# A change to a kernel

A Trainium2 kernel in Tile. Each change is traced through the code before it is run; then its result is given, and at the end why.

## The inputs

From the reference program:

~~~python
D_MODEL = 1024
BATCH = 1
SEQ = 1024
DEPTH = 2
MEM_LEN = 256
Q_BLOCK = 128
MAX_GROUPS = 8
N_BRANCHES = 4
BRANCH_WIDTH = 256
MLA_HEADS = 4
MLA_NOPE = 64
MLA_ROPE = 32
MLA_V = 64
MLA_Q_RANK = 384
MLA_KV_RANK = 256
ROPE_THETA = 10000.0
SB_HEADS = 4
SB_HEAD_DIM = 64
FOX_HEADS = 4
FOX_HEAD_DIM = 64
MEM_HEADS = 4
MEM_HEAD_DIM = 64
MERGE_RANK = 128
RMS_EPS = 1e-6
LN_EPS = 1e-5
DEEPNORM_ALPHA = (2 * DEPTH) ** 0.25
DEEPNORM_BETA = (8 * DEPTH) ** -0.25
IN_SPLITS = (
    MLA_Q_RANK,
    MLA_KV_RANK,
    MLA_ROPE,
    3 * SB_HEADS * SB_HEAD_DIM,
    3 * FOX_HEADS * FOX_HEAD_DIM,
    FOX_HEADS,
    MEM_HEADS * MEM_HEAD_DIM,
    N_BRANCHES * BRANCH_WIDTH,
    MERGE_RANK,
)
IN_WIDTH = sum(IN_SPLITS)
kernel_name = "hybrid_mla_stickbreak_fox_memory_deepnorm"
_drawn_inputs = setup_inputs
def setup_inputs(seed: int = 0) -> dict:
    key = jax.random.key(seed)
    ks = jax.random.split(key, 16)
    f32 = jnp.float32
    def nrm(k, shape, scale):
        return jax.random.normal(k, shape, f32) * scale
    x = nrm(ks[0], (BATCH, SEQ, D_MODEL), 1.0)
    mem = nrm(ks[1], (BATCH, MEM_LEN, D_MODEL), 1.0)
    offsets = jax.random.randint(ks[2], (BATCH, 1), 0, 4096, dtype=jnp.int32)
    positions = (jnp.arange(SEQ, dtype=jnp.int32)[None, :] + offsets).astype(jnp.int32)
    w_in = nrm(ks[3], (DEPTH, D_MODEL, IN_WIDTH), D_MODEL ** -0.5)
    mla_q_norm = 1.0 + nrm(ks[4], (DEPTH, MLA_Q_RANK), 0.02)
    mla_w_qb = nrm(ks[5], (DEPTH, MLA_Q_RANK, MLA_HEADS * (MLA_NOPE + MLA_ROPE)), MLA_Q_RANK ** -0.5)
    mla_kv_norm = 1.0 + nrm(ks[6], (DEPTH, MLA_KV_RANK), 0.02)
    mla_w_kvb = nrm(ks[7], (DEPTH, MLA_KV_RANK, MLA_HEADS * (MLA_NOPE + MLA_V)), MLA_KV_RANK ** -0.5)
    fox_forget_bias = jax.random.uniform(ks[8], (DEPTH, FOX_HEADS), f32, 1.0, 4.0)
    w_mem_kv = nrm(ks[9], (DEPTH, D_MODEL, 2 * MEM_HEADS * MEM_HEAD_DIM), D_MODEL ** -0.5)
    w_merge_up = nrm(ks[10], (DEPTH, MERGE_RANK, N_BRANCHES * D_MODEL), MERGE_RANK ** -0.5)
    w_branch = nrm(ks[11], (DEPTH, N_BRANCHES, BRANCH_WIDTH, D_MODEL), BRANCH_WIDTH ** -0.5 * DEEPNORM_BETA)
    w_out = nrm(ks[12], (DEPTH, D_MODEL, D_MODEL), D_MODEL ** -0.5 * DEEPNORM_BETA)
    ln_gain = 1.0 + nrm(ks[13], (DEPTH, D_MODEL), 0.02)
    ln_bias = nrm(ks[14], (DEPTH, D_MODEL), 0.02)
    return {"x": x, "mem": mem, "positions": positions, "w_in": w_in,
            "mla_q_norm": mla_q_norm, "mla_w_qb": mla_w_qb,
            "mla_kv_norm": mla_kv_norm, "mla_w_kvb": mla_w_kvb,
            "fox_forget_bias": fox_forget_bias, "w_mem_kv": w_mem_kv,
            "w_merge_up": w_merge_up, "w_branch": w_branch, "w_out": w_out,
            "ln_gain": ln_gain, "ln_bias": ln_bias}
def setup_inputs(seed=0):
    import zlib
    import numpy as np
    out = dict(_drawn_inputs(seed))
    spreads = {}
    factors = {'mem': 7.113,
     'mla_q_norm': 8.0,
     'mla_w_qb': 6.643,
     'mla_kv_norm': 8.0,
     'mla_w_kvb': 5.13,
     'fox_forget_bias': 4.014,
     'w_mem_kv': 6.679}
    for name, (base, spread) in spreads.items():
        noise = np.random.default_rng([zlib.crc32(name.encode()), seed]).standard_normal(out[name].shape)
        drawn = base * np.exp(spread * noise) if base else spread * noise
        out[name] = __import__('jax').numpy.asarray(drawn.astype(out[name].dtype))
    for name, factor in factors.items():
        out[name] = (out[name] * factor).astype(out[name].dtype)
    return out
~~~

## The kernel

This version passes the check below. Parts that the changes do not touch are left out, as marked.

~~~python
import itertools
from contextlib import ExitStack
import numpy as np
import concourse.bass as bass
import concourse.tile as tile
from concourse import mybir
from concourse._compat import with_exitstack
from concourse.masks import make_identity
F32 = mybir.dt.float32
F32R = mybir.dt.float32r
I32 = mybir.dt.int32
AF = mybir.ActivationFunctionType
ALU = mybir.AluOpType
AX = mybir.AxisListType
PSUM = bass.MemoryType.PSUM
DRAM = bass.MemoryType.DRAM
P = 128
D = 1024
S = 1024
DEPTH = 2
AHEAD = 2
LAG = 2
WARM = 8
MG_EARLY = 26
MG_FROM = 20
MG_EVERY = 4
CQ_STEPS = 1
QPE_STEPS = 3
MG_LATE = 16
Q_ORDER = (3, 0, 2, 1)
NB = S // P
KT = D // P
MEM = 256
QR, KVR, ROPE = 384, 256, 32
HALF = 512
BIG = float(2.0**100)
ALPHA = float((2 * DEPTH) ** 0.25)
# ... lines 38 to 45 left out
TWO_PI = 2.0 * np.pi
ALL = slice(0, P)
def two_pi_parts():
    parts, rest = [], TWO_PI
    for bits in (8, 9, 10):
        e = int(np.floor(np.log2(rest)))
        q = 2.0 ** (e - bits + 1)
        c = np.floor(rest / q) * q
        parts.append(float(c))
        rest -= c
    parts.append(float(np.float32(rest)))
    return parts
@with_exitstack
def decoder_trunk(ctx: ExitStack, tc: tile.TileContext, x, x_t, mem_t, positions, w_a, w_s, mla_q_norm, mla_w_qb,
# ... lines 60 to 63 left out
    cp = ctx.enter_context(tc.tile_pool(name="cp", bufs=1))
    up = ctx.enter_context(tc.tile_pool(name="up", bufs=64))
    wp = ctx.enter_context(tc.tile_pool(name="wp", bufs=5))
    rp = ctx.enter_context(tc.tile_pool(name="rp", bufs=3))
    hp = ctx.enter_context(tc.tile_pool(name="hp", bufs=4))
    tp = ctx.enter_context(tc.tile_pool(name="tp", bufs=2))
    sp = ctx.enter_context(tc.tile_pool(name="sp", bufs=8))
    pst = ctx.enter_context(tc.tile_pool(name="pst", bufs=2, space=PSUM))
    psj = ctx.enter_context(tc.tile_pool(name="psj", bufs=4, space=PSUM))
    psy = ctx.enter_context(tc.tile_pool(name="psy", bufs=2, space=PSUM))
    dp = ctx.enter_context(tc.tile_pool(name="dp", bufs=1, space=DRAM))
    uid = [0]
    def nm(s):
        uid[0] += 1
        return f"{s}_{uid[0]}"
    def U(s, dt=F32R):
        return up.tile([P, HALF], dt, tag="U", name=nm(s))
    def W(s, w=S):
        if w <= HALF:
            return U(s, F32)[:, :w]
        return wp.tile([P, S], F32, tag="W", name=nm(s))[:, :w]
    def K(s, w=S):
        if w <= HALF:
            return U(s, F32)[:, :w]
        return wp.tile([P, S], F32, tag="K", name=nm(s), bufs=2)[:, :w]
    def TMP(s="tmp"):
        return tp.tile([P, HALF], F32, tag="tmp", name=nm(s))
    def SM(s, n=1):
        return sp.tile([P, 16], F32, tag="sm", name=nm(s))[:, :n]
    def PJ(s="pj"):
        return psj.tile([P, HALF], F32, tag="pj", name=nm(s))
    def PT(s="pt"):
        return pst.tile([P, HALF], F32, tag="pt", name=nm(s))
    def PY(s):
        return psy.tile([P, HALF], F32, tag="y", name=nm(s))
    def PS(s="sc"):
        return psj.tile([P, HALF], F32, tag="pj", name=nm(s))
    def f(ap):
        return ap.bitcast(F32)
    table_load = [None]
    table_users = []
    def after(later, earlier):
        tc.add_manual_dep(later.ins, earlier.ins.name,
                          mybir.DependencyInfo(mybir.DependencyClass.NoSync, mybir.DependencyReason.DATA), reason="table")
    def tfn(*args, **kw):
        i = act.activation(*args, **kw)
        if table_load[0] is not None:
            after(i, table_load[0])
        table_users.append(i)
    table_name = [None]
    def table(name):
        if name == table_name[0]:
            return
        table_name[0] = name
        i = act.preload_act_table_set(name)
        for u in table_users:
            after(i, u)
        table_users.clear()
        table_load[0] = i
    def split_evac(src, h, l, scale=None):
        if scale is None:
            act.copy(h, src)
            return dve.tensor_tensor(l, src, f(h), ALU.subtract)
        else:
            act.activation(h, src, AF.Copy, scale=scale)
            dve.scalar_tensor_tensor(l, src, scale, f(h), ALU.mult, ALU.subtract)
    hold = [None, None]
    def split_pool(src, h, l):
        i = pool.tensor_scalar(h, src, 1.0, 1.0, ALU.mult, ALU.mult)
        if hold[0] is not None:
            after(i, hold[0])
        pool.tensor_tensor(l, src, f(h), ALU.subtract)
    ident_f = TMP("ident_f")[:, :P]
    make_identity(nc, ident_f)
    ident_r = cp.tile([P, P], F32R, name="ident_r")
    act.copy(ident_r, ident_f)
    ident = f(ident_r)
    mask = cp.tile([P, HALF], F32, name="mask")
    pool.memset(mask, 0.0)
    pool.affine_select(mask[:, HALF - P:], mask[:, HALF - P:], [[-1, P]], ALU.is_ge, -BIG, base=0, channel_multiplier=1)
    unseen = cp.tile([P, S], mybir.dt.bfloat16, name="unseen")
    dve.memset(unseen, 0.0)
    pool.affine_select(unseen[:, S - P:], unseen[:, S - P:], [[-1, P]], ALU.is_gt, 1.0, base=0, channel_multiplier=1)
    ones = cp.tile([P, P], F32, name="ones")
    pool.memset(ones, 1.0)
    tri = cp.tile([P, P], F32, name="tri")
    pool.affine_select(tri, ones, [[1, P]], ALU.is_ge, 0.0, base=0, channel_multiplier=-1)
    zero = unseen[:, :HALF]
    ps = psy.tile([P, HALF], F32, tag="y", name="warm")
    for _ in range(WARM):
        pe.matmul(ps, zero[:, :P], zero, start=True, stop=True)
    xs = dp.tile([S, D], F32, name="xs")
    ckv_d = dp.tile([S, KVR], F32, name="ckv_d")
    cq_d = dp.tile([QR, S], F32, name="cq_d")
    y_d = dp.tile([2 * KVR, S], F32, name="y_d")
    gt_d = dp.tile([KVR, S], F32, name="gt_d")
    c_d = dp.tile([4, S], F32, name="c_d")
    def rsqrt(dst, m, n):
        t = SM("rs_t", n)
        tfn(t, m, AF.Ln)
        tfn(dst, t, AF.Exp, scale=-0.5)
        dve.tensor_tensor(t, dst, dst, ALU.mult)
        dve.tensor_tensor(t, t, m, ALU.mult)
        dve.tensor_scalar(t, t, -0.5, 1.5, ALU.mult, ALU.add)
        dve.tensor_tensor(dst, dst, t, ALU.mult)
    xT = {}
    last_load = [None]
    def transpose_x(half, tiles, apart=False):
        for k in range(KT):
            ps = PT("xtp") if k % 2 else PJ("xtp")
            for t in range(4):
                pe.transpose(ps[:, t * P:(t + 1) * P], tiles[t][k], ident)
            h, l = U("xTh"), U("xTl")
            if apart:
# ... lines 178 to 180 left out
                pool.tensor_tensor(l, raw, f(h), ALU.subtract)
            else:
                split_evac(ps, h, l)
            xT[(k, half)] = (h, l)
            yield
    def wload(n):
        raw = rp.tile([P, HALF], F32, tag="wr", name=nm("wr"))
        i = nc.sync.dma_start(raw, w_s[n])
        if n < 4:
            after(i, last_load[0])
        wh = hp.tile([P, HALF], F32R, tag="wh", name=nm("wh"))
        wl = hp.tile([P, HALF], F32R, tag="wl", name=nm("wl"))
        split_pool(raw, wh, wl)
        return [(wh, wl, c) for c in range(0, HALF, P)]
    def wload_o(src, k, col, tag, home):
        raw = rp.tile([P, HALF], F32, tag="wr", name=nm("wr"))
        nc.sync.dma_start(raw, src[k * P:(k + 1) * P, col * HALF:(col + 1) * HALF])
        if home != "U":
            t = wp.tile([P, 2, HALF], F32R, tag=home, name=nm(tag), bufs=5 if home == "W" else 2)
            h, l = t[:, 0], t[:, 1]
        else:
            h, l = U(tag + "h"), U(tag + "l")
        split_pool(raw, h, l)
        return h, l
    def passes(ps, stat, mov, nk):
        for k in range(nk):
            (ah, al), (bh, bl) = stat[k], mov[k]
            pe.matmul(ps, ah, bh, start=k == 0, stop=False)
            pe.matmul(ps, ah, bl, start=False, stop=False)
            pe.matmul(ps, al, bh, start=False, stop=k == nk - 1)
            yield
    pending = []
    class Stream:
        def __init__(self):
            self.next = 0
            self.blocks = []
        def pull(self, ahead=8):
            while len(self.blocks) < ahead and self.next < w_s.shape[0]:
                self.blocks += wload(self.next)
                self.next += 1
        def take(self, n, ahead=8):
            self.pull(n)
            r, self.blocks = self.blocks[:n], self.blocks[n:]
            self.pull(ahead)
            return [(wh[:, c:c + P], wl[:, c:c + P]) for wh, wl, c in r]
        def take_two(self):
            self.pull(2)
            (wh, wl, c), self.blocks = self.blocks[0], self.blocks[2:]
            self.pull()
            return wh[:, c:c + 2 * P], wl[:, c:c + 2 * P]
    st = Stream()
    def xmov(half):
        return [xT[(k, half)] for k in range(KT)]
    def proj(evac):
        w = st.take(KT)
        for half in range(2):
            ps = PJ()
            yield from passes(ps, w, xmov(half), KT)
            evac(ps, half)
    def two_halves():
        return [None, None], [None, None]
    def stack_pair(dst, scale, copies_first=False):
        def evac(ps, half):
            a, b = U("opA"), U("opB")
            def lead(t, r0):
                act.activation(t[r0:r0 + 64, :], ps[r0:r0 + 64, :], AF.Copy, scale=scale)
            def rest(t, r0):
                lo = 64 - r0
                dve.scalar_tensor_tensor(t[lo:lo + 64, :], ps[r0:r0 + 64, :], scale, f(t[r0:r0 + 64, :]),
                                         ALU.mult, ALU.subtract)
            if copies_first:
# ... lines 252 to 254 left out
                rest(b, 64)
            else:
                lead(a, 0)
                rest(a, 0)
# ... lines 259 to 278 left out
    def pair_qkv(op, scale):
        op["q"], op["k"] = two_halves(), two_halves()
        yield from proj(stack_pair(op["q"], scale))
        yield from proj(stack_pair(op["k"], 1.0))
        vT = [None, None]
        def evac(ps, half):
            vT[half] = U("vT", F32)
            act.copy(vT[half], ps)
        yield from proj(evac)
        op["v"] = v_from_T(vT, NB)
        yield
    def swapped(q, head, qg):
        s2 = tp.tile([P, 256], F32R, tag="s2", name=nm("s2"), bufs=3)
        src = q[head][qg // 2][:, (qg % 2) * 256:(qg % 2) * 256 + 256]
        nc.sync.dma_start(f(s2[0:64, :]), f(src[64:128, :]))
        nc.sync.dma_start(f(s2[64:128, :]), f(src[0:64, :]))
        return s2
    class Unit:
        def __init__(self, op, head, qg, kind, aux=None):
            self.op, self.head, self.qg, self.kind, self.aux = op, head, qg, kind, aux
            self.p = []
        def prep(self):
            self.s2 = swapped(self.op["q"], self.head, self.qg)
            if self.kind == "fox":
                self.aux()
        def qk(self, o, i, kk, c0, n):
            op, h, qg = self.op, self.head, self.qg
            c = (qg % 2) * 256 + i * P
            mla = self.kind == "mla"
            pe.matmul(o, op["q"][h][qg // 2][:, c:c + P], kk, start=True, stop=False)
            pe.matmul(o, self.s2[:, i * P:(i + 1) * P], kk, start=False, stop=not mla)
            if mla:
                pe.matmul(o, op["qpe"][h][qg // 2][:, c:c + P], op["kpe"][c0 // HALF][:, :n], start=False, stop=True)
        def scores(self):
            op, h = self.op, self.head
            if self.kind == "mem":
# ... lines 315 to 319 left out
                mx = SM("mx", 2)
                dve.tensor_reduce(mx, v3, AX.X, ALU.max, negate=True)
                p = W("p", HALF)
                sm = SM("sm", 2)
# ... lines 324 to 332 left out
            for i in range(2):
                qb = 2 * self.qg + i
                w = (qb + 1) * P
                if self.kind == "sb":
                    bt, kt = W("bt", w), K("kt", w)
                else:
                    p = (K if i and self.kind == "mla" else W)("p", w)
                    bias = None
                    mx, sm = SM("mx", 2), SM("sm")
# ... lines 342 to 346 left out
                for c0 in range(0, w, HALF):
# ... lines 348 to 352 left out
                    if self.kind == "sb":
                        tfn(kt[:, c], ps, AF.Sigmoid, scale=-1.0)
                        tfn(bt[:, c], ps, AF.Sigmoid)
                        if c0 + n == w:
                            pool.affine_select(bt[:, w - P:], bt[:, w - P:], [[-1, P]], ALU.is_gt, 0.0, base=0, channel_multiplier=1)
                    else:
                        if bias is not None:
                            b = bias[:, c]
                        elif c0 + n == w:
                            b = mask[:, HALF - n:]
                        else:
                            b = mask[:, 0:1].broadcast_to((P, n))
                        dve.tensor_tensor_reduce(out=p[:, c], in0=ps, in1=b, scale=-1.0,
                                                 scalar=mx[:, 0:1] if c0 else 3.0e38, op0=ALU.add, op1=ALU.min,
                                                 accum_out=mx[:, 1:2] if c0 else mx[:, 0:1])
                if self.kind == "sb":
                    dve.tensor_tensor_scan(kt[:, ::-1], kt[:, ::-1], unseen[:, S - w:][:, ::-1], 1.0, ALU.mult, ALU.max)
                    dve.tensor_tensor(bt[:, :w - 1], bt[:, :w - 1], kt[:, 1:], ALU.mult)
                    self.p.append(bt)
                    continue
                mx = mx[:, 1:2] if w > HALF else mx[:, 0:1]
                tfn(p, p, AF.Exp, bias=mx, scale=-1.0, accum_out=sm)
                dve.reciprocal(sm, sm)
                pool.tensor_scalar(p, p, sm, 1.0, ALU.mult, ALU.mult)
                self.p.append(p)
        def chunks(self):
            if self.kind == "mem":
                return [[(0, 0, 0), (1, 1, 0)]]
            g = self.qg
            return [[(2 * j, 0, 0), (2 * j + 1, 1, 0)] for j in range(g)] + [[(2 * g, 1, 0), (2 * g + 1, 0, 1)]]
        def values(self):
            chs = self.chunks()
            for j, ch in enumerate(chs):
                pt = PT()
                lo = HALF
                for b, s, q0 in ch:
                    for i in range(q0, 2):
                        c = s * 256 + i * P
                        lo = min(lo, c)
                        pe.transpose(pt[:, c:c + P], self.p[i][:, b * P:(b + 1) * P], ident)
                ph = tp.tile([P, HALF], F32R, tag="ph", name=nm("ph"), bufs=LAG + 1)
                pl = tp.tile([P, HALF], F32R, tag="pl", name=nm("pl"), bufs=LAG + 1)
                split_evac(pt[:, lo:], ph[:, lo:], pl[:, lo:])
                yield
                products.append((self, j, len(chs), ch, ph, pl))
                if len(products) > LAG:
                    product()
                    yield
        def add_heads(self):
            y = self.y
            if self.op["y"][self.qg // 2] is None:
                self.op["y"][self.qg // 2] = U("y", F32)
            yt = self.op["y"][self.qg // 2]
            c = (self.qg % 2) * 256
            r0 = 64 * self.head
            t = TMP("yc")
            act.copy(t[r0:r0 + 64, :256], y[64 - r0:128 - r0, :])
            dve.tensor_tensor(yt[r0:r0 + 64, c:c + 256], y[r0:r0 + 64, :], t[r0:r0 + 64, :256], ALU.add)
    products = []
    def product():
        u, j, n_ch, ch, ph, pl = products.pop(0)
        if j == 0:
            u.y = psy.tile([P, HALF], F32, tag="y", name=nm("y"))[:, :256]
        seq = [(b, s, q0, ph) for b, s, q0 in ch] + [(b, s, q0, pl) for b, s, q0 in reversed(ch)]
        for n, (b, s, q0, src) in enumerate(seq):
            pe.matmul(u.y[:, q0 * P:256], u.op["v"][b][:, u.head, :], src[:, s * 256 + q0 * P:s * 256 + 256],
                      start=j == 0 and n == 0, stop=j == n_ch - 1 and n == len(seq) - 1)
        if j == n_ch - 1:
            u.add_heads()
    def chain(*gens):
        for g in gens:
            yield from g
    def weave(main, side, every, finish=True):
        for n, _ in enumerate(main):
            yield
            if n % every == every - 1:
                next(side, None)
        yield from side if finish else ()
    def drain(g):
        for _ in g:
            pass
    def steps(g, n):
        for _ in range(n):
            if next(g, 0) == 0:
                return
    flight = []
    def finish(filler, every):
        while flight:
            for _ in flight.pop(0).values():
                steps(filler, every)
        while products:
            product()
            steps(filler, every)
        drain(filler)
    def run(units, filler, total, rest=True):
        order = list(units)
        gaps = sum(len(u.chunks()) * 2 + (1 if u.kind == "mem" else 2 + 2 * (u.qg // 2)) for u in units)
        done = [0, 0]
        def gap():
            done[0] += 1
            want = done[0] * total // gaps
            steps(filler, want - done[1])
            done[1] = want
        for i, u in enumerate(order):
            if i == 0:
                u.prep()
            if i + 1 < len(order):
                order[i + 1].prep()
            for _ in u.scores():
                gap()
            flight.append(u)
            if len(flight) > AHEAD:
                for _ in flight.pop(0).values():
                    gap()
        if rest:
            drain(filler)
    def load_x(half, k):
        raw = U("xr", F32)
        last_load[0] = nc.sync.dma_start(raw, x_t[k * P:(k + 1) * P, half * HALF:(half + 1) * HALF])
        return raw
    def split_x(half, k, raw):
        h, l = U("xTh"), U("xTl")
        xT[(k, half)] = (h, l)
        return split_evac(raw, h, l)
    wA = []
    wA_raw = []
    def load_wA(layer, k0, k1):
        for k in range(k0, k1):
            raw = U("wAr", F32)[:, :292]
            nc.sync.dma_start(raw, w_a[layer, k * P:(k + 1) * P, :])
            wA_raw.append(raw)
    def split_wA(n=KT):
        while wA_raw and n:
            n -= 1
            raw = wA_raw.pop(0)
            wh, wl = U("wAh")[:, :292], U("wAl")[:, :292]
            act.copy(wh, raw)
            i = pool.tensor_tensor(wl, raw, f(wh), ALU.subtract)
            wA.append((wh, wl))
        return i
    x_raw = {}
    for k in range(KT):
        x_raw[(k, 0)] = load_x(0, k)
        load_wA(0, k, k + 1)
    for k in range(KT):
        split_x(0, k, x_raw.pop((k, 0)))
        hold[0] = split_wA(1)
    for k in range(KT):
        x_raw[(k, 1)] = load_x(1, k)
    def split_late():
        for k in range(KT):
            hold[1] = split_x(1, k, x_raw.pop((k, 1)))
            yield
    late_x = [split_late]
    pos_i = cp.tile([P, NB], I32, name="pos_i")
    after(nc.sync.dma_start(pos_i, positions.rearrange("o (b p) -> p (o b)", p=P), allow_slow_non_contiguous=True), last_load[0])
    pos_f = cp.tile([P, NB], F32, name="pos_f")
    inv = cp.tile([P, 16], F32, name="inv")
    freqs = (10000.0 ** (-np.arange(0, ROPE, 2, dtype=np.float64) / ROPE)).astype(np.float32)
    for j in range(16):
        pool.memset(inv[:, j:j + 1], float(freqs[j]))
    cosT = cp.tile([P, NB, 16], F32, name="cosT")
    sinT = cp.tile([P, NB, 16], F32, name="sinT")
    def angles():
        after(dve.tensor_copy(pos_f, pos_i), hold[1])
        ang = up.tile([P, NB, 16], F32, tag="U", name="ang")
        turns = up.tile([P, NB, 16], F32, tag="U", name="turns")
        for b in range(NB):
            dve.tensor_scalar(ang[:, b, :], inv, pos_f[:, b:b + 1], 1.0, ALU.mult, ALU.mult)
        parts = two_pi_parts()
        magic = float(1.5 * 2.0**23)
        for dst, shift in ((sinT, 0.0), (cosT, 0.25)):
            dve.tensor_scalar(turns, ang, float(1.0 / TWO_PI), shift, ALU.mult, ALU.add)
            dve.tensor_scalar(turns, turns, magic, 1.0, ALU.add, ALU.mult)
            dve.tensor_scalar(turns, turns, -magic, 1.0, ALU.add, ALU.mult)
            prev = ang
            for c in parts:
                dve.scalar_tensor_tensor(dst, turns, -c, prev, ALU.mult, ALU.add)
                prev = dst
# ... lines 532 to 535 left out
    for layer in range(DEPTH):
        last_layer = layer == DEPTH - 1
        xsrc = x[0] if layer == 0 else xs
        if layer:
            load_wA(layer, 4, KT)
            split_wA()
        st.pull()
        ckv = [U("ckv", F32).rearrange("p (b c) -> p b c", b=2) for _ in range(4)]
        kpn = tp.tile([P, NB, ROPE], F32, tag="kpn", name=nm("kpn"), bufs=1)
        fn = tp.tile([P, NB, 4], F32, tag="fn", name=nm("fn"), bufs=1)
        ssk = SM("ssk", NB)
        for b in range(NB):
            if b == 4:
                drain(late_x.pop()())
            ps = PJ("pA")
            toks = [tuple(t[:, (b % 4) * P:(b % 4) * P + P] for t in xT[(k, b // 4)]) for k in range(KT)]
            drain(passes(ps[:, :292], toks, wA, KT))
            act.copy(ckv[b // 2][:, b % 2, :], ps[:, :256])
            dve.tensor_copy(kpn[:, b, :], ps[:, 256:288])
# ... lines 555 to 563 left out
        fb = tp.tile([P, 4], F32, tag="fb", name=nm("fb"), bufs=1)
# ... lines 565 to 567 left out
        lf = tp.tile([P, NB, 4], F32, tag="lf", name=nm("lf"), bufs=1)
# ... lines 569 to 574 left out
        lff = lf.rearrange("p b h -> p (b h)")
        pe.matmul(ps[:, 0:32], tri, lff, start=True, stop=True)
        pe.matmul(ps[:, 64:96], ones, lff, start=True, stop=True)
        c_nat = tp.tile([P, 4, NB], F32, tag="cn", name=nm("cn"), bufs=1)
        pre = tp.tile([P, NB, 4], F32, tag="pre", name=nm("pre"), bufs=1)
# ... lines 580 to 597 left out
        rot = tp.tile([P, NB, ROPE], F32, tag="rot", name=nm("rot"), bufs=1)
        rt2 = tp.tile([P, NB, 16], F32, tag="rt2", name=nm("rt2"), bufs=1)
        def rope(dst, src, cs, sn, t, mul):
            x1, x2 = src[..., 0:16], src[..., 16:32]
            mul(dst[..., 0:16], x1, cs, ALU.mult)
            mul(t, x2, sn, ALU.mult)
            mul(dst[..., 0:16], dst[..., 0:16], t, ALU.subtract)
            mul(dst[..., 16:32], x1, sn, ALU.mult)
            mul(t, x2, cs, ALU.mult)
            mul(dst[..., 16:32], dst[..., 16:32], t, ALU.add)
        rope(rot, kpn, cosT, sinT, rt2, pool.tensor_tensor)
        def ckb_for(hg):
            t = K("ckb")
            nc.sync.dma_start(t, c_d[hg].partition_broadcast(P))
            return t
        def fox_units(op, pair):
            us = []
            for h in range(2):
                cell = []
                def aux(h=h, cell=cell):
                    if not cell:
                        cell.append(ckb_for(2 * pair + h))
                    return cell[0], c_nat, 2 * pair + h
                us += [Unit(op, h, g, "fox", aux) for g in Q_ORDER]
            return us
        def new_op():
            return {"y": [None, None]}
        def units(op, kind):
            return [Unit(op, h, g, kind) for h in range(2) for g in Q_ORDER]
        ys = {}
# ... lines 628 to 630 left out
        def evac_mr(ps, half):
            h, l = U("mrh"), U("mrl")
            split_evac(ps, h, l)
            mr[half] = (h, l)
        gq = tp.tile([P, 3], F32, tag="gq", name=nm("gq"), bufs=1)
        gk = tp.tile([P, 2], F32, tag="gk", name=nm("gk"), bufs=1)
        for g, src in ((gq, mla_q_norm), (gk, mla_kv_norm)):
            after(nc.sync.dma_start(g, src[layer].rearrange("(k p) -> p k", p=P), allow_slow_non_contiguous=True), last_load[0])
        sq = [None, None]
        rq = tp.tile([P, NB], F32, tag="rq", name=nm("rq"), bufs=1)
        def cq_proj():
            for i in range(3):
                def evac(ps, half):
                    t = U("cq", F32)
                    act.copy(t, ps)
                    nc.sync.dma_start(cq_d[i * P:(i + 1) * P, half * HALF:(half + 1) * HALF], t)
                    if i == 0:
                        sq[half] = U("sq", F32)
                        pool.tensor_tensor(sq[half], t, t, ALU.mult)
                    else:
                        q2 = TMP("q2")
                        pool.tensor_tensor(q2, t, t, ALU.mult)
                        pool.tensor_tensor(sq[half], sq[half], q2, ALU.add)
                yield from proj(evac)
        def cq_norm():
            ss = SM("ssq", NB)
            ps = PT("ssp")
            for b in range(NB):
                pe.matmul(ps[:, 2 * b:2 * b + 1], sq[b // 4][:, (b % 4) * P:(b % 4) * P + P], ones[:, 0:1], start=True, stop=True)
                yield
            dve.tensor_scalar(ss, ps[:, 0:16].rearrange("p (b t) -> p b t", t=2)[:, :, 0], 1.0 / QR, 1e-6, ALU.mult, ALU.add)
            yield
            rsqrt(rq, ss, NB)
            yield
# ... lines 665 to 667 left out
        def load_mem():
            for k0 in range(0, KT, 2):
                raw = U("memr", F32).rearrange("p (k c) -> p k c", k=2)
                nc.sync.dma_start(raw, mem_t[k0 * P:(k0 + 2) * P, :].rearrange("(k p) c -> p k c", p=P))
                mem_raws.append(raw)
        def split_mem():
            for raw in mem_raws:
                h, l = U("memh"), U("meml")
                split_evac(raw.rearrange("p k c -> p (k c)"), h, l)
                for k in range(2):
                    memT.append((h[:, k * 256:(k + 1) * 256], l[:, k * 256:(k + 1) * 256]))
                yield
            mem_raws.clear()
        def mem_k(pair):
            w = st.take(KT)
            ps = PJ("mk")
            yield from passes(ps[:, :MEM], w, memT, KT)
            a = U("mk")
            ks = (a[:, 0:MEM], a[:, MEM:])
            for t, r0 in zip(ks, (0, 64)):
                act.copy(t[r0:r0 + 64, :], ps[r0:r0 + 64, :MEM])
            for t, r0 in zip(ks, (0, 64)):
                lo = 64 - r0
                dve.tensor_tensor(t[lo:lo + 64, :], ps[r0:r0 + 64, :MEM], f(t[r0:r0 + 64, :]), ALU.subtract)
            mo[pair]["k"] = ks
        def mem_v():
            pss = [PJ("mv")[:, :256] for _ in range(2)]
            for k in range(KT):
                wh, wl = st.take_two()
                for b in range(2):
                    th, tl = (m[:, b * P:(b + 1) * P] for m in memT[k])
                    pe.matmul(pss[b], th, wh, start=k == 0, stop=False)
                    pe.matmul(pss[b], tl, wh, start=False, stop=False)
                    pe.matmul(pss[b], th, wl, start=False, stop=k == KT - 1)
                yield
            for pair in range(2):
# ... lines 704 to 712 left out
        def gate_evac(n, pair):
            def evac(ps, half):
# ... lines 715 to 717 left out
                if (n, pair) in ys:
                    y = ys[(n, pair)][half]
                    pool.tensor_tensor(y, y, t, ALU.mult)
                    if n != 2:
                        r = (0 if n == 1 else KVR) + pair * P
                        nc.sync.dma_start(y_d[r:r + P, half * HALF:(half + 1) * HALF], y)
                        ys[(n, pair)][half] = None
                else:
                    nc.sync.dma_start(gt_d[pair * P:(pair + 1) * P, half * HALF:(half + 1) * HALF], t)
            return evac
        def gate(n, pair):
            yield from proj(gate_evac(n, pair))
        drain(pair_qkv(fox[0], SC64))
        fox[0].update(new_op())
        ys[(2, 0)] = fox[0]["y"]
        run(fox_units(fox[0], 0), pair_qkv(fox[1], SC64), 49)
        fox[1].update(new_op())
        ys[(2, 1)] = fox[1]["y"]
        run(fox_units(fox[1], 1), pair_qkv(sb[0], SC64), 49)
        sb[0].update(new_op())
        ys[(1, 0)] = sb[0]["y"]
        table("sigmoid_and_others")
        cqs = cq_proj()
        run(units(sb[0], "sb"), chain(pair_qkv(sb[1], SC64), itertools.islice(cqs, 2 * KT)), 65)
        sb[1].update(new_op())
        ys[(1, 1)] = sb[1]["y"]
        for pair in range(2):
            mo[pair]["q"] = two_halves()
        run(units(sb[1], "sb"), chain(cqs, proj(evac_mr), gate(2, 0)), 64)
        table("natural_log_exp_and_others")
        load_mem()
# ... lines 749 to 752 left out
        for pair in range(2):
            mo[pair].update(new_op())
        run(units(mo[0], "mem") + units(mo[1], "mem"), chain(proj(stack_pair(mo[1]["q"], SC64)), mem_k(1), gate(2, 1), gate(1, 0), gate(1, 1)), 72)
        for pair in range(2):
            ys[(3, pair)] = mo[pair]["y"]
        finish(chain(gate(0, 0), gate(0, 1)), 2)
        wkv_h, wkv_l = [], []
        for k in range(2):
            raw = rp.tile([P, HALF], F32, tag="wr", name=nm("wr"))
# ... lines 762 to 773 left out
        t4k = wp.tile([P, NB, 4, ROPE], F32R, tag="W", name=nm("t4"))
# ... lines 775 to 779 left out
        def mla_ckvT():
# ... lines 781 to 790 left out
            for half in range(2):
# ... lines 792 to 797 left out
                yield
        ml = [{"q": two_halves(), "k": two_halves(), "v": []} for _ in range(2)]
        def wsl(h, l, n, c0):
            return [(h[k][:, c0:c0 + P], l[k][:, c0:c0 + P]) for k in range(n)]
        def mla_k(pair):
            for half in range(2):
                ps = PJ()
                yield from passes(ps, wsl(wkv_h, wkv_l, 2, pair * P), [ckvT[(k, half)] for k in range(2)], 2)
                stack_pair(ml[pair]["k"], 1.0, True)(ps, half)
        def mla_v(half):
            for b in range(0, 4, 2):
# ... lines 809 to 818 left out
                for t, src in ts:
                    dve.tensor_tensor(t[:, :, 64:128], src, f(t[:, :, 0:64]), ALU.subtract)
                    for pair in range(2):
                        ml[pair]["v"].append(t[:, 2 * pair:2 * pair + 2])
                yield
        qpe = [[None, None] for _ in range(4)]
# ... lines 825 to 827 left out
        def load_cq(half):
            for k in range(3):
                t = U("cq", F32)
                nc.sync.dma_start(t, cq_d[k * P:(k + 1) * P, half * HALF:(half + 1) * HALF])
                cq_raw[half].append(t)
        def split_cq(half):
            ps = PT("rqb")
            for b in range(4):
                c = 4 * half + b
                pe.transpose(ps[:, b * P:(b + 1) * P], rq[:, c:c + 1].broadcast_to((P, P)), ident)
            for t in cq_raw[half]:
                dve.tensor_tensor(t, t, ps, ALU.mult)
                h, l = U("cqh"), U("cql")
                k = len(cqT[half])
                split_evac(t, h, l, gq[:, k:k + 1])
                cqT[half].append((h, l))
                yield CQ_STEPS
            cq_raw[half].clear()
        wq_h, wq_l = [], []
        def load_wq():
            for k in range(3):
                raw = rp.tile([P, HALF], F32, tag="wr", name=nm("wr"))
                nc.sync.dma_start(raw[:, :384], mla_w_qb[layer, k * P:(k + 1) * P, :])
                h, l = U("wqh"), U("wql")
                sv = raw[:, :384].rearrange("p (h c) -> p h c", h=4)
                for c0, c1, d0 in ((0, 64, 0), (64, 96, 256)):
                    n = 4 * (c1 - c0)
                    hv, lv = (t[:, d0:d0 + n].rearrange("p (h c) -> p h c", h=4) for t in (h, l))
                    split_pool(sv[:, :, c0:c1], hv, lv)
                wq_h.append(h)
                wq_l.append(l)
        def mla_q(half):
            for pair in range(2):
                ps = PJ()
                yield from passes(ps, wsl(wq_h, wq_l, 3, pair * P), cqT[half], 3)
                stack_pair(ml[pair]["q"], SC96, True)(ps, half)
        def mla_qpe(half):
            ps = PJ("qpeT")
            yield from passes(ps, wsl(wq_h, wq_l, 3, 256), cqT[half], 3)
            qT = U("qT", F32)
            act.copy(qT, ps)
            yield QPE_STEPS
            ps = PT("qpe")
            for b in range(4):
                pe.transpose(ps[:, b * P:(b + 1) * P], qT[:, b * P:(b + 1) * P], ident)
            src = ps.rearrange("p (b h c) -> p b h c", b=4, h=4)
            qr = U("qr", F32).rearrange("p (b h c) -> p b h c", b=4, h=4)
            qt = TMP("qt")[:, :256].rearrange("p (b h c) -> p b h c", b=4, h=4)
            cs, sn = (t[:, 4 * half:4 * half + 4].unsqueeze(2).broadcast_to((P, 4, 4, 16)) for t in (cosT, sinT))
            rope(qr, src, cs, sn, qt, dve.tensor_tensor)
            pool.tensor_scalar(qr, qr, SC96, 1.0, ALU.mult, ALU.mult)
            for b2 in range(2):
                t4 = wp.tile([P, 2, 4, 4, ROPE], F32R, tag="W", name=nm("qt4"))
                for b in range(2):
                    t = t4[:, b]
                    qb_ = qr[:, 2 * b2 + b].unsqueeze(2).broadcast_to((P, 4, 2, ROPE))
                    act.copy(t[:, :, 0::2, :], qb_)
                    dve.tensor_tensor(t[:, :, 1::2, :], qb_, f(t[:, :, 0::2, :]), ALU.subtract)
                    t4s[half].append(t)
            yield
        def mla_qpT(half):
            for h in range(4):
                pt = PT("qpT")
                for b in range(4):
                    pe.transpose(pt[:, b * P:(b + 1) * P].bitcast(F32R), t4s[half][b][:, h].rearrange("p a c -> p (a c)"), ident_r)
                o = U("qpe")
                act.copy(o, pt)
                qpe[h][half] = o
                yield
            t4s[half].clear()
        yb = {}
        def load_y(n):
            for pair in range(2):
                for half in range(2):
                    if ys[(n, pair)][half] is None:
                        y = ys[(n, pair)][half] = U("y", F32)
                        r = (0 if n == 1 else KVR) + pair * P
                        nc.sync.dma_start(y, y_d[r:r + P, half * HALF:(half + 1) * HALF])
        def split_y(n, half):
            for pair in range(2):
                h, l = U("ybh"), U("ybl")
                split_evac(ys[(n, pair)][half], h, l, 0.25)
                yb[(n, pair, half)] = (h, l)
        acc = {}
        merged = {}
        prep = [True]
        def merge(n, first, final, following, also=None):
            if (n, 0, 0) not in yb:
                load_y(n)
                split_y(n, 0)
                split_y(n, 1)
            for ct in range(KT):
                if ct == KT - (1 if first else 2) and following is not None:
                    load_y(following)
                if also is not None:
                    also(ct)
                blocks = st.take(3)
                wu, wb = blocks[:1], blocks[1:]
                for half in range(2):
                    pg = PT("pg") if final else PY("pg") if prep[0] else PJ("pg")
                    drain(passes(pg, wu, [mr[half]], 1))
                    t = TMP("mg")
                    tfn(t, pg, AF.Tanh, scale=0.5)
                    yield
                    pb = PJ("pb")
                    drain(passes(pb, wb, [yb[(n, pr, half)] for pr in range(2)], 2))
                    if ct == KT - 1 and following is not None:
                        split_y(following, half)
                    if first:
                        acc[(ct, half)] = U("acc", F32)
                        dve.scalar_tensor_tensor(acc[(ct, half)], t, 1.0, pb, ALU.add, ALU.mult)
                    elif final:
                        dve.scalar_tensor_tensor(pb, t, 1.0, pb, ALU.add, ALU.mult)
                        dve.tensor_tensor(pb, pb, acc.pop((ct, half)), ALU.add)
                        h, l = U("mgh"), U("mgl")
                        split_evac(pb, h, l)
                        merged[(ct, half)] = (h, l)
                    else:
                        a = acc[(ct, half)]
                        dve.scalar_tensor_tensor(t, t, 1.0, pb, ALU.add, ALU.mult)
                        dve.tensor_tensor(a, a, t, ALU.add)
                    yield
            for pr in range(2):
                for half in range(2):
                    del yb[(n, pr, half)]
        mg = chain(merge(2, True, False, 1), merge(1, False, False, 3), merge(3, False, False, None))
        def last_gates():
            ws = [st.take(KT, 0), st.take(KT, 0)]
            for half in range(2):
                if half:
                    yield 1
                for pair in range(2):
                    ps = PJ()
                    yield from passes(ps, ws[pair], xmov(half), KT)
                    gate_evac(3, pair)(ps, half)
                    if half == 1 and pair == 0:
                        st.pull()
            xT.clear()
        split_y(2, 0)
        split_y(2, 1)
        side = last_gates()
        while next(side) != 1:
            pass
        def step(f):
            f()
            yield
        main = chain(mla_ckvT(), mla_k(0), mla_k(1), step(load_wq), step(lambda: load_cq(1)), mla_v(0), mla_v(1),
                     split_cq(1), step(lambda: load_cq(0)), mla_qpe(1), split_cq(0), mla_q(1), mla_qpe(0), mla_qpT(1), mla_q(0), mla_qpT(0))
        def early():
            for _ in side:
                yield
            for _ in range(MG_EARLY):
                next(mg)
                yield
        n_main = 0
        e = early()
        for extra in main:
            if extra is not None:
                steps(e, extra)
                continue
            n_main += 1
            if n_main < MG_FROM or (n_main - MG_FROM) % MG_EVERY == 0:
                next(e, None)
        drain(e)
        for pair in range(2):
            ml[pair]["kpe"] = kpe
            ml[pair]["qpe"] = [qpe[2 * pair], qpe[2 * pair + 1]]
        for pair in range(2):
            ml[pair].update(new_op())
        prep[0] = False
        run(units(ml[0], "mla") + units(ml[1], "mla"), mg, 96 - MG_EARLY - MG_LATE, False)
        finish(mg, 1)
        for pair in range(2):
            for half in range(2):
                y = ml[pair]["y"][half]
                g = U("gate", F32)
                nc.sync.dma_start(g, gt_d[pair * P:(pair + 1) * P, half * HALF:(half + 1) * HALF])
                pool.tensor_tensor(y, y, g, ALU.mult)
            ys[(0, pair)] = ml[pair]["y"]
        wo = [[], []]
        drain(merge(0, False, True, None, lambda k: wo[0].append(wload_o(w_out[layer], k, 0, "wo", "W" if k < 5 else "K" if k < 7 else "U"))))
        del mr
        table("natural_log_exp_and_others")
        stats = tp.tile([P, NB, 2, 6], F32, tag="bst", name=nm("bst"), bufs=1)
        gb = []
        res = {}
        nat = {}
        cs = [slice(0, HALF), slice(HALF, D)]
        dst = out[0] if last_layer else xs
        def ln(t):
            mv = SM("mv", 2)
            dve.bn_aggr(mv, stats[:, t])
            m, r, u = SM("var", 1), SM("rstd", 1), SM("rs_t", 1)
            dve.tensor_scalar(m, mv[:, 1:2], 1e-5, 1.0, ALU.add, ALU.mult)
            tfn(u, m, AF.Ln)
            tfn(r, u, AF.Exp, scale=-0.5)
            if t < 5:
                o = W("xo")
                os = [o[:, c] for c in cs]
            else:
                os = [U("xo", F32), U("xo", F32)]
            for half, c in enumerate(cs):
                dve.scalar_tensor_tensor(os[half], res.pop((t, half)), mv[:, 0:1], gb[0][:, c], ALU.subtract, ALU.mult)
            dve.scalar_tensor_tensor(u, r, m, r, ALU.mult, ALU.mult)
            dve.tensor_scalar(u, u, -0.5, 1.5, ALU.mult, ALU.add)
            dve.tensor_tensor(r, r, u, ALU.mult)
            for half, c in enumerate(cs):
                dve.scalar_tensor_tensor(os[half], os[half], r, gb[1][:, c], ALU.mult, ALU.add)
                nc.sync.dma_start(dst[t * P:(t + 1) * P, c], os[half])
            nat[t] = [os[k // 4][:, (k % 4) * P:(k % 4) * P + P] for k in range(KT)]
        xrs = []
        todo = [(col, t) for col in range(2) for t in range(NB)]
        def fetch(n):
            while todo and len(xrs) < n:
                col, t = todo.pop(0)
                xr = U("xr", F32)
                nc.sync.dma_start(xr, xsrc[t * P:(t + 1) * P, col * HALF:(col + 1) * HALF])
                xrs.append(xr)
        early_x = iter(())
        for col in range(2):
            if col:
                for src in (ln_gain, ln_bias):
                    g = K("lnp")
                    nc.sync.dma_start(g, src[layer].partition_broadcast(P))
                    gb.append(g)
            for t in range(NB):
                fetch(4)
                if not col:
                    wo[1].append(wload_o(w_out[layer], t, 1, "wo", "U"))
                ps = PJ("po")
                toks = [tuple(m[:, (t % 4) * P:(t % 4) * P + P] for m in merged[(k, t // 4)]) for k in range(KT)]
                drain(weave(passes(ps, toks, wo[col], KT), early_x, 2, t == NB - 1))
                r = U("res", F32)
                dve.scalar_tensor_tensor(r, xrs.pop(0), ALPHA, ps, ALU.mult, ALU.add)
                dve.bn_stats(stats[:, t, col], r)
                res[(t, col)] = r
                if col:
                    ln(t)
                    if t == 4 and not last_layer:
                        early_x = transpose_x(0, [nat.pop(i) for i in range(4)], True)
                    if t == 5 and not last_layer:
                        load_wA(layer + 1, 0, 4)
                        split_wA()
            wo[col] = None
        if not last_layer:
            late_x.append(lambda n4=[nat[i] for i in range(4, 8)]: transpose_x(1, n4))
        nat.clear()
        merged.clear()
_INS = ("x", "x_t", "mem_t", "positions", "w_a", "w_s", "mla_q_norm", "mla_w_qb", "mla_kv_norm", "mla_w_kvb",
        "fox_forget_bias", "w_out", "ln_gain", "ln_bias")
def weight_blocks(d, layer):
    w_in, w_mem = d["w_in"][layer], d["w_mem_kv"][layer]
    def tile_of(w, c0):
        return [w[k * P:(k + 1) * P, c0:c0 + P] for k in range(KT)]
    res = []
    for base, pair in ((FOX0, 0), (FOX0, 1), (SB0, 0), (SB0, 1)):
        for i in range(3):
# ... lines 1085 to 1088 left out
    res += tile_of(w_mem, 0)
    for k in range(KT):
        res += [w_mem[k * P:(k + 1) * P, 256:256 + P], w_mem[k * P:(k + 1) * P, 256 + P:]]
    res += tile_of(w_in, MQ0 + P)
# ... lines 1093 to 1095 left out
    for n in (2, 1, 3, 0):
        for ct in range(KT):
            c = slice(ct * P, (ct + 1) * P)
            res += [d["w_merge_up"][layer][:, n * D + ct * P:n * D + (ct + 1) * P],
                    d["w_branch"][layer][n, :P, c], d["w_branch"][layer][n, P:, c]]
    return res
def layout(inputs):
    d = {n: np.asarray(a) for n, a in inputs.items()}
    d["x_t"] = d["x"][0].T
    d["mem_t"] = d["mem"][0].T
    d["w_a"] = np.concatenate([d["w_in"][:, :, QR:QR + KVR + ROPE], d["w_in"][:, :, FF0:FF0 + 4]], axis=2)
    blocks = [b for layer in range(DEPTH) for b in weight_blocks(d, layer)]
    d["w_s"] = np.stack([np.concatenate(blocks[i:i + 4], axis=1) for i in range(0, len(blocks), 4)])
    return {n: np.ascontiguousarray(d[n]) for n in _INS}
def kernel(**inputs):
    import concourse.bacc as bacc
    from concourse.bass_utils import run_bass_kernel_spmd
    nc = bacc.Bacc("TRN2", target_bir_lowering=False, num_devices=1)
    arrays, args = {}, []
    for name, a in layout(inputs).items():
        arrays[f"in_{name}_dram"] = a
        args.append(nc.dram_tensor(f"in_{name}_dram", a.shape, mybir.dt.from_np(a.dtype), kind="ExternalInput").ap())
    args.append(nc.dram_tensor("out_0_dram", (1, S, D), F32, kind="ExternalOutput").ap())
    with tile.TileContext(nc, schedule_with_timeline_sim=True) as tc:
        decoder_trunk(tc, *args)
    r = run_bass_kernel_spmd(nc, [arrays], core_ids=[0])
    return r.results[0]["out_0_dram"]
~~~

## The check

Each version is built for the chip and then run in the instruction-level simulator with its race detector on. The run must end, and the outputs must be finite and agree with the reference within bounds. A version can fail by a data race, a semaphore race, a deadlock, NaN or inf, wrong values, a read of memory that it has not written, or a refusal by the build. The simulator fills memory that was never written with NaN and refuses most reads of bytes that still belong to an earlier tile. Tile gives a tile its slot at its first write; tiles of one tag take their slots in the order in which the code first writes them, while other ready work may be reordered; a deadlock over slots is found when the kernel is built.

## Change 1, to the kernel above

~~~diff
--- before.py
+++ after.py
@@ -436,13 +436,14 @@
             if next(g, 0) == 0:
                 return
     flight = []
-    def finish(filler, every):
+    def finish(filler, every, over=lambda: None):
         while flight:
             for _ in flight.pop(0).values():
                 steps(filler, every)
         while products:
             product()
             steps(filler, every)
+        over()
         drain(filler)
     def run(units, filler, total, rest=True):
         order = list(units)
@@ -917,7 +918,7 @@
                 split_y(n, 0)
                 split_y(n, 1)
             for ct in range(KT):
-                if ct == KT - (1 if first else 2) and following is not None:
+                if ct == KT - 2 and following is not None:
                     load_y(following)
                 if also is not None:
                     also(ct)
@@ -996,7 +997,7 @@
             ml[pair].update(new_op())
         prep[0] = False
         run(units(ml[0], "mla") + units(ml[1], "mla"), mg, 96 - MG_EARLY - MG_LATE, False)
-        finish(mg, 1)
+        finish(mg, 1, lambda: prep.__setitem__(0, True))
         for pair in range(2):
             for half in range(2):
                 y = ml[pair]["y"][half]
~~~

### Trace

1. The diff, hunk by hunk.
   - `finish` gains `over`, called after `flight` and `products` are empty and before `drain(filler)`. The default does nothing.
   - In `merge`, the first merge calls `load_y(following)` at ct 6 instead of ct 7. This touches four `U` tiles (64 slots) and DMA reads of `y_d`.
   - The mla `finish` sets `prep[0]` to True, so later non-final `pg` tiles come from `PY` (tag "y", 2 banks) instead of `PJ` (tag "pj", 4 banks).

2. Is the callback safe in Python? `prep = [True]` is made inside the layer loop and `merge` reads `prep[0]` at each half. `prep.__setitem__(0, True)` mutates that list. The mem call `finish(chain(...), 2)` uses the default. The final merge takes `PT("pg") if final` first, so it is unaffected. This closes on the conditional's order.

3. Does `PY` collide with attention outputs? `while products: product()` has ended, and each unit's last product calls `u.add_heads()`, whose copy and add are the last readers of `y`. No new "y" tile of a unit follows in this layer. Each `pg` is [P, 512] fp32, one 2 KiB bank. `passes(pg, wu, [mr[half]], 1)` starts with `start=True` and writes all 512 columns, and `tfn(t, pg, AF.Tanh...)` is the only reader. With two slots, pg of trip n+2 waits only for the tanh of trip n. The tanh needs a `tmp` slot, freed by the accumulation of an earlier trip. No cycle forms.

4. When does the moved load run? Each ct has four yields, so step 4k+1 of `mg` opens ct k. Step 25 opens ct 6; step 29 opens ct 7. `early()` takes 26 steps, so the load moves from `run` into the preparation.

5. Where in the preparation? `side` has 16 yields left (two pairs of eight). Taking two yields for the partly hidden `mla_ckvT`, `main` gives 45 plain yields. Nineteen have n_main below 20; 20, 24, 28, 32, 36, 40, 44 add seven; the extras are 3+3+3+3 = 12. That is 38 steps, 22 of them from `mg`. Steps 23 to 26 therefore fall in `drain(e)`, after the mla operands are coded. The temporaries `wqh`, `cqh`, `qT`, `qr` can be released without any later `U` tile.

6. Are the `y_d` bytes written? `gate_evac(1, ...)` stores n = 1 at rows 0 to 255 before the mem run ends. `gate_evac(3, ...)` uses rows 256 to 511. Both precede step 25 in code, and Tile tracks the DRAM tile's read after write. `load_y` fills only entries set to None, and `split_y(1, half)` still comes at ct 7. Contents stay the same.

7. Does the earlier hold fill `U`? Tiles lasting past step 25: q 8, k 8, qpe 8, `mr` 4, `yb[(2, ...)]` 8. Taking v as 8 and kpe as 2 (their allocations are left out) gives 46. With 12 `acc` and 4 raw y the count is 62. After both ct 6 halves it is 64. The former code reached the same 46 + 14 + 4 = 64 at step 29, so the maximum of long-lived tiles is unchanged.

8. What now overlaps it? `run` has 128 gaps for 54 steps: step 27 at gap 3, 28 at gap 5, 29 at gap 8, 30 at gap 10. Unit 1 (g = 0) takes two `U` p tiles between gaps 4 and 6, formerly before the load and now after it. On the assumed count, p[0] takes slot 64. `acc[(6,1)]` waits for p[0], which its transpose into `PT` frees; unit 0's preceding values use `PT`, `ph` and psy, and no later `U`. Then p[1] finds 64 held.

9. Is p[1] a cycle? Raw y is freed by `split_y(1, 0)`, whose `ybh` follows p[1] in `U` order, so that path does not help. `yb[(2, pr, 0)]` is last read by the ct 7 half 0 `pb` matmul, which writes only "pj". One pj slot stays with unit 1's second score tile; the other three rotate through unit 2's scores, whose p tiles are tags W and K, then `pg` and `pb`. That matmul can run and free four `U` slots for p[1]. The suspected cycle opens, provided the unseen operand counts do not exceed those assumed.

10. Weighing. Values, banks and ordering hold. The riskiest access is the early `load_y(1)` into `U`, with possible failure by a slot deadlock at build. It is relieved by the last reads of `yb[(2, pr, 0)]` in `drain(passes(pb, wb, ...))`. The margin is thin and rests partly on left-out lines of `mla_v` and the kpe code. The forecast is that the version passes, with deadlock the main alternative.

Verdict before the run: it passes the check (chance of passing: 62 in 100).

### Result

The version deadlocked.

~~~text
DeadlockException: Deadlock detected!
Tile wh_1554_6574 (needed by I-6576, InstTensorScalarPtr from kernel.py::132) is waiting for a slot of tag 'wh' of pool 'hp' (bufs=4); all of that tag's slots are held by wh_1379_5975, wh_1400_6060, wh_1429_6160, wh_1519_6450.
Tile p_1463_6282 (needed by I-6298, InstCustomDveAnt from kernel.py::365) is waiting for a slot of tag 'U' of pool 'up' (bufs=64); all of that tag's slots are held by acc_1310_5708, acc_1314_5729, acc_1327_5782, acc_1336_5828, acc_1348_5864, acc_1358_5900, acc_1363_5917, acc_1375_5966, acc_1386_5997, acc_1397_6048, acc_1405_6077, acc_1416_6123, acc_1437_6196, acc_1468_6296, kpe_1267_5532, kpe_1269_5542, mrh_854_3743, mrh_876_3836, mrl_855_3744, mrl_877_3837, opA_1271_5560, opA_1282_5597, opA_1285_5616, opA_1288_5635, opA_1390_6015, opA_1393_6031, opA_1433_6176, opA_1438_6201, opB_1272_5561, op [cut]
Tile pg_1479_6328 (needed by I-6329, InstMatmult from kernel.py::208) is waiting for a slot of tag 'pj' of pool 'psj' (bufs=4); all of that tag's slots are held by sc_1466_6285, sc_1472_6305, sc_1477_6319, sc_1478_6324.
Tile s2_1531_6496 (needed by I-6497, InstDMACopy from kernel.py::293) is waiting for a slot of tag 's2' of pool 'tp' (bufs=3); all of that tag's slots are held by s2_1462_6279, s2_1473_6313, s2_1513_6438.
Tile wr_1680_7015 (needed by I-7016, InstDMACopy from kernel.py::188) is waiting for a slot of tag 'wr' of pool 'rp' (bufs=3); all of that tag's slots are held by wr_1553_6572, wr_1585_6683, wr_1648_6903.
If the tiles on a line above must be live at the same time, raise bufs= for their tag or give some of them another tag.
  line 1120, in kernel: with tile.TileContext(nc, schedule_with_timeline_sim=True) as tc:
~~~

## Trying a fix

`p_1463` finds all 64 `U` slots held (the list is cut, but shows 14 `acc`). It is unit 1's p[0], named after unit 2's `s2_1462`. `load_y` at `KT - 2` adds four `y` before step 28 writes `acc_1468` (I-6296), ahead of p[0] at I-6298. That instruction also first-writes `mx`, so later `sm` tiles wait too. Hence `sc_1466`, `sc_1472`, `sc_1477` and `sc_1478` stay unread and fill `pj`; `pg_1479`, which precedes ct 7's `pb`, waits, so neither `yb` of branch 2 nor raw `y` is freed. Unit 1 needs two `U` slots there. Loading only half 0 early supplies them and keeps part of the early load; half 1 can follow at ct 7. Later merges keep their full load.

~~~diff
--- before.py
+++ after.py
@@ -898,7 +898,7 @@
             t4s[half].clear()
         yb = {}
-        def load_y(n):
+        def load_y(n, halves=2):
             for pair in range(2):
-                for half in range(2):
+                for half in range(halves):
                     if ys[(n, pair)][half] is None:
                         y = ys[(n, pair)][half] = U("y", F32)
@@ -919,6 +919,6 @@
                 split_y(n, 1)
             for ct in range(KT):
-                if ct == KT - 2 and following is not None:
-                    load_y(following)
+                if ct >= KT - 2 and following is not None:
+                    load_y(following, 1 if first and ct == KT - 2 else 2)
                 if also is not None:
                     also(ct)
~~~

The 64 held slots become 62 at p[0], so both p tiles of unit 1 fit, their `mx` tiles follow, and the score banks drain for `pg`. From ct 7 the `U` demand equals that of the passing kernel. The `None` test keeps the second call from reloading half 0, and `split_y(1, 0)` needs only that half. The remaining risk is the later switch of `pg` to two `y` banks, which the deadlock hid; its readers look independent, so passing is likely. Chance of passing: 88 in 100.

The patched version passed the check.

The pass confirms that two fewer raw `y` tiles before ct 7 let unit 1's p tiles through, and that the new `pg` banks hold in this combination; neither hunk was tested alone, and the patched version was not run on a chip. The patch cures the fault for the check. It gives up half 1's load at ct 6 in the first merge, which returns to ct 7. The try calls I-6296 the write of `acc_1468`, but that number is taken when the tile is made, as `pg_1479_6328` with I-6329 shows; the write itself comes between 6296 and I-6298, so the order holds.

## Why change 1 failed

The rule comes from the check's description: a tile takes its slot at its first write, and the tiles of one tag are first written in code order. The kernel before the change was protected by `ct == KT - (1 if first else 2)`. It kept all four raw tiles out until ct 7, so that they came after unit 1's p tiles in the order of `U`.

On a chip. The build stops while the instructions are being ordered, so no program exists and nothing reaches a chip.

The trace in hindsight. The message bears out step 7's total of 64, though that rested partly on left-out lines. Step 8 went wrong in saying "p[0] takes slot 64" and that `acc[(6,1)]` waits for it. By its own schedule, step 28 comes at gap 5. Unit 0 (qg 3) uses gaps 1 to 4, so gap 5 is unit 1's first, and ids 6285, 6296, 6298 show that the `acc` write lies between the score matmul and the reduction. The two p tiles are first written after gaps 5 and 6, not "between gaps 4 and 6".

Step 5 was wrong to place steps 23 to 26 in `drain(e)`, after the mla operands are coded. The thirteenth `acc` of the message, `acc_1437`, belongs to step 26, and its number precedes `opA_1438`, the last `opA` tile of `mla_q(0)`. The generators with left-out lines therefore yield more often than step 5 took. The deadlock does not turn on this.

Step 8 also spoke of "unit 0's preceding values". `if len(flight) > AHEAD` with `AHEAD = 2` runs no values until unit 2 has been scored, so p[0]'s transpose comes after ct 7's `pg`.

Step 9 assumed that "the other three rotate" in `pj`. By gap 8, where step 8 placed step 29, one score tile had come from each of gaps 5 to 8: four tiles for four banks, just before `PJ("pg")`. Unit 2's reductions cannot free theirs, whatever tag their p tiles use: the first one also first-writes an `mx` tile, whose tag "sm" is taken in code order behind unit 1's. The relief that step 10 relied on fails with step 9. Listing the `pj` requests and the tiles that each reduction first-writes, in code order, would have exposed the cycle before the run.

To carry over. When a load moves earlier in interleaved generators and its tag reaches its limit, place each first write at its exact gap. Then check that the instruction whose last read frees a slot does not itself depend, through any tag's slots or their first-write order, on an instruction that waits for that slot.
